# A change to a kernel

A Trainium2 kernel in Tile for eight cores. Each change is traced through the code before it is run; then its result is given, and at the end why.

## The inputs

From the reference program:

~~~python
D_MODEL = 1024
BATCH = 1
SEQ = 512
DEPTH = 1
CHUNK = 64
D_MIX = D_MODEL
D_A = D_MIX // 2
D_B = D_MIX - D_A
H_A = 8
DH_A = D_A // H_A
H_B = 8
DH_B = D_B // H_B
SGU_BLOCK = 128
Q_BLOCK = 128
D_FF = 2816
N_SUB = 3
OFF_Z_A = 0
OFF_Q = 2 * D_A
OFF_K = OFF_Q + D_B
OFF_V = OFF_K + D_B
OFF_F = OFF_V + D_B
N_IN = OFF_F + H_B
EPS = 1e-6
NEG_INF = -1e30
kernel_name = 'hybrid_sgu_fox_macaron_block'
_first_inputs = setup_float32
_narrow_inputs = setup_float32
_drawn_inputs = setup_float32
def setup_float32(seed: int = 0) -> dict:
    key = jax.random.key(0)
    ks = jax.random.split(key, 20)
    f32 = jnp.float32
    n = lambda k, shape, s: jax.random.normal(k, shape, f32) * s
    return {
        'x': n(ks[0], (BATCH, SEQ, D_MODEL), 1.0),
        'c': n(ks[1], (BATCH, D_MODEL), 1.0),
        'w_ada': n(ks[2], (DEPTH, D_MODEL, N_SUB * 3 * D_MODEL), 0.1 * D_MODEL ** -0.5),
        'b_ada': n(ks[3], (DEPTH, N_SUB * 3 * D_MODEL), 0.01),
        'norm_pre_g': 1.0 + n(ks[4], (DEPTH, N_SUB, D_MODEL), 0.02),
        'norm_post_g': 1.0 + n(ks[5], (DEPTH, N_SUB, D_MODEL), 0.02),
        'ffn_w_gate': n(ks[6], (DEPTH, 2, D_MODEL, D_FF), D_MODEL ** -0.5),
        'ffn_w_up': n(ks[7], (DEPTH, 2, D_MODEL, D_FF), D_MODEL ** -0.5),
        'ffn_w_down': n(ks[8], (DEPTH, 2, D_FF, D_MODEL), D_FF ** -0.5),
        'w_in': n(ks[9], (DEPTH, D_MODEL, N_IN), D_MODEL ** -0.5),
        'sgu_ln_g': 1.0 + n(ks[10], (DEPTH, D_A), 0.02),
        'sgu_ln_b': n(ks[11], (DEPTH, D_A), 0.02),
        'sgu_w': n(ks[12], (DEPTH, H_A, SGU_BLOCK, SGU_BLOCK), SGU_BLOCK ** -0.5),
        'sgu_b': 1.0 + n(ks[13], (DEPTH, H_A, SGU_BLOCK), 0.02),
        'fox_b_f': 2.0 + n(ks[14], (DEPTH, H_B), 0.5),
        'gnorm_a_g': 1.0 + n(ks[15], (DEPTH, D_A), 0.02),
        'gnorm_b_g': 1.0 + n(ks[16], (DEPTH, D_B), 0.02),
        'w_out': n(ks[17], (DEPTH, D_MIX, D_MODEL), D_MIX ** -0.5),
    }
def setup_float32(seed=0):
    import zlib
    import numpy as np
    out = dict(_first_inputs(seed))
    spreads = {}
    factors = {'norm_post_g': 2.973,
     'sgu_ln_g': 8.0,
     'sgu_ln_b': 8.0,
     'sgu_b': 7.465,
     'gnorm_a_g': 5.815,
     'gnorm_b_g': 5.674}
    for name, (base, spread) in spreads.items():
        noise = np.random.default_rng([zlib.crc32(name.encode()), seed]).standard_normal(out[name].shape)
        drawn = base * np.exp(spread * noise) if base else spread * noise
        out[name] = __import__('jax').numpy.asarray(drawn.astype(out[name].dtype))
    for name, factor in factors.items():
        out[name] = (out[name] * factor).astype(out[name].dtype)
    return out
def setup_float32(seed=0):
    out = dict(_narrow_inputs(seed))
    wider = {'sgu_ln_g': 6.95, 'sgu_ln_b': 6.8, 'sgu_b': 6.5, 'gnorm_a_g': 4.9, 'gnorm_b_g': 4.91}
    for name, times in wider.items():
        mean = out[name].mean()
        out[name] = (mean + times * (out[name] - mean)).astype(out[name].dtype)
    return out
def setup_float32(seed=0):
    import zlib
    import numpy as np
    out = dict(_drawn_inputs(seed))
    spreads = {}
    factors = {}
    for name, (base, spread) in spreads.items():
        noise = np.random.default_rng([zlib.crc32(name.encode()), seed]).standard_normal(out[name].shape)
        drawn = base * np.exp(spread * noise) if base else spread * noise
        out[name] = __import__('jax').numpy.asarray(drawn.astype(out[name].dtype))
    for name, factor in factors.items():
        out[name] = (out[name] * factor).astype(out[name].dtype)
    return out
def setup_inputs():
    return {k: jnp.asarray(v).astype(jnp.bfloat16) for k, v in setup_float32(0).items()}
~~~

## The kernel

This version passes the check below.

~~~python
from concourse import mybir, dve_ops
import concourse.bass as bass
AF = mybir.ActivationFunctionType
OP = mybir.AluOpType
AX = mybir.AxisListType
BF = mybir.dt.bfloat16
F32 = mybir.dt.float32
ALL = ("core_a", "core_b", "hbm")
GRP = [list(range(8))]
EPS = 1e-6
NCH = 2
CT = 512 // NCH
OWN = CT // 8
NT = CT // 128
FW = OWN * 8
INFO = mybir.DependencyInfo(mybir.DependencyClass.Sync, mybir.DependencyReason.DATA)
def input_shard_spec():
    return {
        "c": (None, ALL),
        "w_ada": (None, ALL, None),
        "ffn_w_gate": (None, None, None, ALL),
        "ffn_w_up": (None, None, None, ALL),
        "ffn_w_down": (None, None, ALL, None),
        "sgu_ln_g": (None, ALL),
        "sgu_ln_b": (None, ALL),
        "sgu_w": (None, ALL, None, None),
        "sgu_b": (None, ALL, None),
        "fox_b_f": (None, ALL),
    }
def kernel(tc, ins, outs):
    nc = tc.nc
    PE, ACT, DVE, POOL, SP = nc.tensor, nc.scalar, nc.vector, nc.gpsimd, nc.sync
    out = outs[0]
    from contextlib import ExitStack
    with ExitStack() as es:
        cp = es.enter_context(tc.sbuf_pool(name="const", bufs=1))
        wp = es.enter_context(tc.sbuf_pool(name="work", bufs=2))
        w1 = es.enter_context(tc.sbuf_pool(name="work1", bufs=1))
        ps_gu = es.enter_context(tc.psum_pool(name="psgu", bufs=3))
        ps_dn = es.enter_context(tc.psum_pool(name="psdn", bufs=2))
        ps_y = es.enter_context(tc.psum_pool(name="psy", bufs=1))
        ps_st = es.enter_context(tc.psum_pool(name="psst", bufs=1))
        ps_m = es.enter_context(tc.psum_pool(name="psm", bufs=1))
        def after(load, ins):
            tc.add_manual_dep(load.ins, ins.ins.name, INFO, reason="load order")
        ACT.preload_act_table_set("natural_log_exp_and_others")
        cT = cp.tile([128, 1], BF, name="cT")
        wada = cp.tile([128, 9216], BF, name="wada")
        vecn = cp.tile([128, 128], BF, name="vecn")
        xn = [cp.tile([128, 1024], BF, name=f"xn{t}") for t in range(4)]
        wg = [cp.tile([128, 8, 352], BF, name=f"wg{s}") for s in range(2)]
        wu = [cp.tile([128, 8, 352], BF, name=f"wu{s}") for s in range(2)]
        wd = [cp.tile([128, 3, 1024], BF, name=f"wd{s}") for s in range(2)]
        xo = cp.tile([8 * 8, 1024], BF, name="xo")
        FT = [(0, 128), (128, 128), (256, 96)]
        def load_x(t, e):
            return e.dma_start(out=xn[t][:], in_=ins["x"][0, t * 128:(t + 1) * 128, :])
        def load_gu(w, key, s, k0, k1, e):
            return e.dma_start(out=w[s][:, k0:k1, :], in_=ins[key][0, s, k0 * 128:k1 * 128, :].rearrange("(k p) f -> p k f", p=128))
        def load_d(s, part, e):
            if part == 0:
                return e.dma_start(out=wd[s][:, 0:2, :], in_=ins["ffn_w_down"][0, s, 0:256, :].rearrange("(k p) d -> p k d", p=128))
            return e.dma_start(out=wd[s][0:96, 2, :], in_=ins["ffn_w_down"][0, s, 256:352, :])
        ACT.dma_start(out=cT[:], in_=ins["c"][0, :].rearrange("(p o) -> p o", o=1))
        load_x(0, SP)
        load_x(1, SP)
        SP.dma_start(out=wada[:, 0:2048], in_=ins["w_ada"][0, :, 0:2048])
        ACT.dma_start(out=vecn[0:72, :], in_=ins["b_ada"][0, :].rearrange("(r c) -> r c", c=128))
        ACT.dma_start(out=vecn[72:96, :], in_=ins["norm_pre_g"][0].rearrange("s (r c) -> (s r) c", c=128))
        load_gu(wg, "ffn_w_gate", 0, 0, 4, SP)
        ident = cp.tile([128, 128], BF, name="ident")
        ones = cp.tile([1, 128], BF, name="ones")
        c10 = cp.tile([128, 128], BF, name="c10")
        blk = cp.tile([128, 128], BF, name="blk")
        maskn = cp.tile([128, 128], BF, name="maskn")
        tri = cp.tile([128, 128], F32, name="tri")
        onesf = cp.tile([128, 128], F32, name="onesf")
        epsf = cp.tile([128, 1], F32, name="epsf")
        POOL.memset(ident[:], 0.0)
        POOL.affine_select(ident[:], ident[:], [[-1, 128]], OP.not_equal, 1.0, base=0, channel_multiplier=1)
        POOL.memset(maskn[:], 0.0)
        POOL.affine_select(maskn[:], maskn[:], [[-1, 128]], OP.is_ge, -1e30, base=0, channel_multiplier=1)
        DVE.memset(onesf[:], 1.0)
        POOL.affine_select(tri[:], onesf[:], [[1, 128]], OP.is_ge, 0.0, base=0, channel_multiplier=-1)
        DVE.memset(ones[:], 1.0)
        DVE.memset(epsf[:], EPS)
        DVE.memset(c10[:], 2.0 ** -10)
        DVE.memset(blk[:], 0.0)
        DVE.memset(blk[0:64, 0:64], 2.0 ** -9)
        DVE.memset(blk[64:128, 64:128], 2.0 ** -9)
        def rsqrt(v, n, tag, scale=1.0):
            l = wp.tile([128, n], F32, name=f"rl{tag}")
            r = wp.tile([128, n], F32, name=f"rr{tag}")
            ACT.activation(l[:], v, AF.Ln, scale=scale, bias=epsf[:, 0:1])
            ACT.activation(r[:], l[:], AF.Exp, scale=-0.5)
            return r
        def sigmoid(o, x, scale=1.0):
            ACT.activation(o, x, AF.Exp, scale=-scale)
            ACT.activation(o, o, AF.Ln, bias=1.0)
            ACT.activation(o, o, AF.Exp, scale=-1.0)
        vecT = cp.tile([128, 128], F32, name="vecT")
        mods = cp.tile([128, 72], F32, name="mods")
        Ssc = [cp.tile([128, 8], F32, name=f"S{s}") for s in range(3)]
        Gsc = [cp.tile([128, 8], F32, name=f"G{s}") for s in range(3)]
        scb = cp.tile([128, 1], BF, name="scb")
        def ada(b0, b1, tag):
            n = b1 - b0
            mp = ps_m.tile([128, n], F32, name="m")
            for b in range(b0, b1):
                PE.matmul(mp[:, b - b0:b - b0 + 1], wada[:, b * 128:(b + 1) * 128], scb[:], start=True, stop=True)
            mine = cp.tile([128, n], F32, name=f"adam{tag}")
            allm = cp.tile([128, 8, n], F32, name=f"adaa{tag}")
            DVE.tensor_copy(mine[:], mp[:])
            with tc.collective(replica_groups=GRP, shared_outs=[allm[:]], sems=1, stream="a") as cc:
                k = cc.remote_dma_broadcast_einops(allm[:], mine[:], remote_sem=cc.sems[0], repeat="R p f -> S p R f")
                cc.wait_inc(cc.sems[0], k, acquire=[allm[:]])
            yield cc
            DVE.tensor_reduce(mods[:, b0:b1], allm[:].rearrange("p r f -> p f r"), AX.X, OP.add)
            DVE.tensor_add(mods[:, b0:b1], mods[:, b0:b1], vecT[:, b0:b1])
            yield
        def mod_scale(s):
            c0 = (s * 3 + 1) * 8
            DVE.scalar_tensor_tensor(Ssc[s][:], mods[:, c0:c0 + 8], 1.0, vecT[:, 72 + 8 * s:80 + 8 * s], OP.add, OP.mult)
        def mod_gate(s):
            c0 = (s * 3 + 2) * 8
            DVE.scalar_tensor_tensor(Gsc[s][:], mods[:, c0:c0 + 8], 1.0, vecT[:, 96 + 8 * s:104 + 8 * s], OP.add, OP.mult)
        def shift(s):
            return mods[:, s * 24:s * 24 + 8]
        th_c = cp.tile([128, 1], F32, name="th_c")
        sigmoid(th_c[:], cT[:])
        DVE.tensor_mul(scb[:], th_c[:], cT[:])
        hT0 = [cp.tile([128, 8, CT], BF, name=f"hT0_{ch}") for ch in range(NCH)]
        def xstat(ch):
            ssq = wp.tile([128, NT], F32, name="ssq")
            j0 = w1.tile([128, 1024], BF, name="junk0")
            j1 = w1.tile([128, 1024], BF, name="junk1")
            a, b = xn[ch * NT], xn[ch * NT + 1]
            ACT.activation(j0[:], a[:], AF.Square, accum_out=ssq[:, 0:1])
            DVE.custom_op(dve_ops.TENSOR_TENSOR_REDUCE, out=j1[:], in0=b[:], in1=b[:], s0=0.0, s1=1.0, accum_out=ssq[:, 1:2])
            r = rsqrt(ssq[:], NT, "x", 1.0 / 1024)
            ACT.activation(a[:], a[:], AF.Copy, scale=r[:, 0:1])
            DVE.tensor_scalar(b[:], b[:], r[:, 1:2], None, OP.mult)
        def xtrans(ch):
            tps = []
            for d4 in range(0, 8, 4):
                tp = ps_dn.tile([128, 4, CT], BF, name="dn")
                for t in range(NT):
                    for dd in range(4):
                        PE.transpose(tp[:, dd, t * 128:(t + 1) * 128], xn[ch * NT + t][:, (d4 + dd) * 128:(d4 + dd + 1) * 128], ident[:])
                tps.append(tp)
            return tps
        def xmod(ch, tps):
            for dt in range(8):
                src = tps[dt // 4][:, dt % 4, :]
                if dt % 2 == 0:
                    DVE.tensor_scalar(hT0[ch][:, dt, :], src, Ssc[0][:, dt:dt + 1], mods[:, dt:dt + 1], OP.mult, OP.add)
                else:
                    ACT.activation(hT0[ch][:, dt, :], src, AF.Identity, scale=Ssc[0][:, dt:dt + 1], bias=mods[:, dt:dt + 1])
        xstat(0)
        ga = ada(0, 16, "a")
        cca = next(ga)
        tps = xtrans(0)
        vps = ps_st.tile([128, 128], BF, name="st")
        PE.transpose(vps[:, 0:96], vecn[0:96, :], ident[0:96, 0:96])
        DVE.tensor_copy(vecT[:, 0:96], vps[:, 0:96])
        for l in (load_gu(wg, "ffn_w_gate", 0, 4, 8, SP), load_gu(wu, "ffn_w_up", 0, 0, 4, SP),
                  load_gu(wu, "ffn_w_up", 0, 4, 8, SP), load_x(2, SP), load_x(3, SP), load_d(0, 0, SP), load_d(0, 1, SP)):
            after(l, cca.last_trigger) if False else None
        next(ga)
        mod_scale(0)
        xmod(0, tps)
        vecm = cp.tile([32, 128], BF, name="vecm")
        SP.dma_start(out=vecm[0:24, :], in_=ins["norm_post_g"][0].rearrange("s (r c) -> (s r) c", c=128))
        SP.dma_start(out=vecm[24:32, 0:64], in_=ins["gnorm_b_g"][0, :].rearrange("(r c) -> r c", c=64))
        SP.dma_start(out=vecm[24:32, 64:128], in_=ins["gnorm_a_g"][0, :].rearrange("(r c) -> r c", c=64))
        pid = SP.partition_id()
        for ch in range(NCH):
            SP.dma_start(out=xo[ch * OWN:(ch + 1) * OWN, :], in_=ins["x"][0, bass.ds(pid * OWN + ch * CT, OWN), :])
        SP.dma_start(out=wada[:, 2048:5632], in_=ins["w_ada"][0, :, 2048:5632])
        SP.dma_start(out=wada[:, 5632:9216], in_=ins["w_ada"][0, :, 5632:9216])
        win = cp.tile([128, 8, 321], BF, name="win")
        wsn = cp.tile([128, 128], BF, name="wsn")
        lng = cp.tile([128, 64], BF, name="lng")
        lnb = cp.tile([128, 64], BF, name="lnb")
        sgub = cp.tile([1, 128], BF, name="sgub")
        bfb = cp.tile([128, 1], BF, name="bfb")
        wout = cp.tile([128, 8, 1024], BF, name="wout")
        wsT = cp.tile([128, 128], BF, name="wsT")
        def loads_mix(dep):
            wsrc = ins["w_in"][0]
            ls = []
            ls.append(SP.dma_start(out=win[:, :, 320:321], in_=wsrc[:, bass.ds(pid + 2560, 1)].rearrange("(k p) f -> p k f", p=128)))
            for j, off in ((3, 512), (4, 2048), (0, 1024), (1, 0), (2, 1536)):
                ls.append(SP.dma_start(out=win[:, :, j * 64:(j + 1) * 64], in_=wsrc[:, bass.ds(pid * 64 + off, 64)].rearrange("(k p) f -> p k f", p=128)))
            ls.append(SP.dma_start(out=wsn[:], in_=ins["sgu_w"][0, 0]))
            ls.append(SP.dma_start(out=lng[:], in_=ins["sgu_ln_g"][0:1, :].to_broadcast([128, 64])))
            ls.append(SP.dma_start(out=lnb[:], in_=ins["sgu_ln_b"][0:1, :].to_broadcast([128, 64])))
            ls.append(SP.dma_start(out=sgub[:], in_=ins["sgu_b"][0]))
            ls.append(SP.dma_start(out=bfb[:], in_=ins["fox_b_f"][0:1, :].to_broadcast([128, 1])))
            after(ls[0], dep)
        def loads_out(half, dep):
            for q in range(half * 4, half * 4 + 4, 2):
                for p0, r0 in ((64, 0), (0, 512)):
                    l = SP.dma_start(out=wout[p0:p0 + 64, q:q + 2, :], in_=ins["w_out"][0, r0 + q * 64:r0 + (q + 2) * 64, :].rearrange("(r c) d -> c r d", c=64))
                    after(l, dep)
        def loads_ffn2(which, dep):
            if which == 0:
                ls = [load_gu(wg, "ffn_w_gate", 1, 0, 4, SP), load_gu(wg, "ffn_w_gate", 1, 4, 8, SP)]
            elif which == 1:
                ls = [load_gu(wu, "ffn_w_up", 1, 0, 4, SP), load_gu(wu, "ffn_w_up", 1, 4, 8, SP)]
            else:
                ls = [load_d(1, 0, SP), load_d(1, 1, SP)]
            for l in ls:
                after(l, dep)
        def ffn(s, ch, rhs, gate_first=False):
            actT = wp.tile([128, 3, CT], BF, name="actT")
            gus = {}
            def mm(ft, j):
                f0, fm = FT[ft]
                if ft not in gus:
                    gus[ft] = ps_gu.tile([128, 2, CT], F32, name="gu")
                w = (wg, wu)[j][s]
                for k in range(8):
                    m = PE.matmul(gus[ft][0:fm, j, :], w[:, k, f0:f0 + fm], rhs(k), start=k == 0, stop=k == 7)
                return m
            def act(ft):
                fm = FT[ft][1]
                gu = gus[ft]
                th = wp.tile([128, CT], F32, name="th")
                gt = wp.tile([128, CT], F32, name="gt")
                sigmoid(th[0:fm, :], gu[0:fm, 0, :])
                DVE.tensor_mul(gt[0:fm, :], th[0:fm, :], gu[0:fm, 0, :])
                DVE.tensor_mul(actT[0:fm, ft, :], gt[0:fm, :], gu[0:fm, 1, :])
            if gate_first:
                for ft in range(3):
                    mm(ft, 0)
                for ft in range(3):
                    m = mm(ft, 1)
                    act(ft)
                    yield m
            else:
                for ft in range(3):
                    mm(ft, 0)
                    yield None
                    m = mm(ft, 1)
                    act(ft)
                    yield m
            part = wp.tile([128, 8, 8, OWN], BF, name="part")
            recv = wp.tile([128, 8, FW], BF, name="recv")
            for dp in range(4):
                dn = ps_dn.tile([128, 2, CT], F32, name="dn")
                for j in range(2):
                    dt = dp * 2 + j
                    for ft, (f0, fm) in enumerate(FT):
                        m = PE.matmul(dn[:, j, :], wd[s][0:fm, ft, dt * 128:(dt + 1) * 128], actT[0:fm, ft, :], start=ft == 0, stop=ft == 2)
                o = part[:, :, dp * 2:dp * 2 + 2, :].rearrange("p s t c -> p t s c")
                i = dn[:].rearrange("p t (s c) -> p t s c", c=OWN)
                if dp % 2 == 0:
                    e = ACT.activation(o, i, AF.Copy)
                else:
                    e = DVE.tensor_copy(o, i)
                if dp < 3:
                    yield m
            with tc.collective(replica_groups=GRP, shared_outs=[recv[:]], sems=1, stream=ch) as cc:
                k = cc.remote_dma_broadcast_einops(recv[:], part[:].rearrange("p s t c -> p s (t c)"), remote_sem=cc.sems[0], rearrange="R p S f -> S p R f")
                cc.wait_inc(cc.sems[0], k, acquire=[recv[:]])
            recvs[(s, ch)] = recv
            yield e
        recvs = {}
        def bc_tok(v8):
            return v8.unsqueeze(2).to_broadcast([128, 8, OWN])
        def bc_dt(r):
            return r.unsqueeze(1).to_broadcast([128, 8, OWN])
        def colsum(sq, lhs):
            st = ps_st.tile([128, OWN], F32, name="st")
            for dt in range(8):
                PE.matmul(st[:], lhs[:], sq[:, dt, :], start=dt == 0, stop=dt == 7)
            return st
        def reduce_recv(s, ch):
            y = ps_y.tile([128, 8, OWN], F32, name="y")
            for r in range(8):
                PE.matmul(y[:].rearrange("p t c -> p (t c)"), ident[:], recvs[(s, ch)][:, r, :], start=r == 0, stop=r == 7)
            return y
        xcur = {}
        hgs = {}
        def exchange(s, ch, y, cmat, half):
            x = xcur[(s, ch)]
            sq = wp.tile([128, 8, OWN], BF, name="sq")
            yG = wp.tile([128, 8, OWN], F32, name="yG")
            ACT.activation(sq[:], y[:], AF.Square)
            DVE.scalar_tensor_tensor(yG[:], y[:], half, bc_tok(Gsc[s][:]), OP.mult, OP.mult)
            yield
            st = colsum(sq, cmat)
            yield
            r = rsqrt(st[:], OWN, "n")
            t = wp.tile([128, 8, OWN], F32, name="yt")
            DVE.tensor_mul(t[:], yG[:], bc_dt(r[:]))
            if s == 2:
                xb = wp.tile([128, 8, OWN], BF, name="xb")
                DVE.tensor_add(xb[:], t[:], x[:])
                yield
                op_ = ps_m.tile([OWN, 1024], BF, name="m")
                for dt in range(8):
                    PE.transpose(op_[:, dt * 128:(dt + 1) * 128], xb[:, dt, :], ident[:])
                ob = w1.tile([OWN, 1024], BF, name="ob")
                ACT.activation(ob[:, 0:512], op_[:, 0:512], AF.Copy)
                DVE.tensor_copy(ob[:, 512:1024], op_[:, 512:1024])
                og = w1.tile([OWN, 8, 1024], BF, name="og")
                with tc.collective(replica_groups=GRP, shared_outs=[og[:]], sems=1, stream=ch) as cc:
                    k = cc.remote_dma_broadcast_einops(og[:], ob[:], remote_sem=cc.sems[0], repeat="R p f -> S p R f")
                    cc.wait_inc(cc.sems[0], k, acquire=[og[:]])
                SP.dma_start(out=out[0, ch * CT:(ch + 1) * CT, :].rearrange("(r c) d -> c r d", c=OWN), in_=og[:])
                yield
                return
            xnew = wp.tile([128, 8, OWN], F32, name=f"xnew{s % 2}")
            DVE.tensor_add(xnew[:], t[:], x[:])
            xcur[(s + 1, ch)] = xnew
            sq2 = wp.tile([128, 8, OWN], BF, name="sq")
            xS = wp.tile([128, 8, OWN], F32, name="xS")
            ACT.activation(sq2[:], xnew[:], AF.Square)
            DVE.tensor_mul(xS[:], xnew[:], bc_tok(Ssc[s + 1][:]))
            yield
            st = colsum(sq2, c10)
            yield
            r = rsqrt(st[:], OWN, "n")
            t = wp.tile([128, 8, OWN], F32, name="yt")
            DVE.tensor_mul(t[:], xS[:], bc_dt(r[:]))
            h = wp.tile([128, 8, OWN], BF, name="h")
            last = DVE.tensor_add(h[:], t[:], bc_tok(shift(s + 1)))
            hg = wp.tile([128, 8, FW], BF, name=f"hg{s}")
            with tc.collective(replica_groups=GRP, shared_outs=[hg[:]], sems=1, stream=ch) as cc:
                if s == 0:
                    k = cc.remote_dma_broadcast_einops(hg[:], h[:], remote_sem=cc.sems[0], repeat="R p t c -> S p t (R c)")
                else:
                    k = cc.remote_dma_broadcast_einops(hg[:], h[:].rearrange("p t c -> p (t c)"), remote_sem=cc.sems[0], repeat="R p f -> S p R f")
                cc.wait_inc(cc.sems[0], k, acquire=[hg[:]])
            hgs[(s + 1, ch)] = hg[:] if s == 0 else hg[:].rearrange("p r (t c) -> p r t c", c=OWN)
            yield last
        kT = cp.tile([64, 512], BF, name="kT")
        vat = cp.tile([128, 4, 64], BF, name="vat")
        ncb = cp.tile([128, 512], F32, name="ncb")
        lf = cp.tile([128, 4], F32, name="lf")
        ys = {}
        def gelu(x, shape, p0, p1, tag):
            sq = wp.tile(shape, F32, name=f"gs{tag}")
            z = wp.tile(shape, F32, name=f"gz{tag}")
            g = wp.tile(shape, F32, name=f"gg{tag}")
            ACT.activation(sq[p0:p1], x, AF.Square)
            DVE.tensor_scalar(sq[p0:p1], sq[p0:p1], 0.044715, 1.0, OP.mult, OP.add)
            DVE.tensor_mul(z[p0:p1], sq[p0:p1], x)
            sigmoid(z[p0:p1], z[p0:p1], 2 * 0.7978845608028654)
            DVE.tensor_mul(g[p0:p1], z[p0:p1], x)
            return g
        def mixer(ch):
            hg = hgs[(1, ch)]
            tb = ch * CT
            T0 = ch * NT
            nat = ps_m.tile([128, NT, 129], F32, name="m")
            for t in range(NT):
                for k in range(8):
                    PE.matmul(nat[:, t, :], hg[:, k, t * 128:(t + 1) * 128], win[:, k, 192:321], start=k == 0, stop=k == 7)
            qu = ps_gu.tile([128, CT], F32, name="gu")
            for k in range(8):
                PE.matmul(qu[:], win[:, k, 0:128], hg[:, k, :], start=k == 0, stop=k == 7)
            kp = ps_gu.tile([64, CT], F32, name="gu")
            for k in range(8):
                PE.matmul(kp[:], win[:, k, 128:192], hg[:, k, :], start=k == 0, stop=k == 7)
            fx = wp.tile([128, NT], F32, name="fx")
            ax = wp.tile([128, NT], F32, name="ax")
            DVE.tensor_scalar(fx[:], nat[:, :, 128], bfb[:, 0:1], None, OP.add)
            DVE.scalar_tensor_tensor(ax[:], fx[:], -1.0, fx[:], OP.mult, OP.max)
            ACT.activation(ax[:], ax[:], AF.Exp, scale=-1.0)
            ACT.activation(ax[:], ax[:], AF.Ln, bias=1.0)
            DVE.scalar_tensor_tensor(lf[:, T0:T0 + NT], fx[:], 0.0, ax[:], OP.min, OP.subtract)
            gv = gelu(nat[:, :, 0:64], [128, NT, 64], 0, 128, "v")
            DVE.tensor_copy(vat[:, T0:T0 + NT, :], nat[:, :, 64:128])
            vst = wp.tile([128, 2, NT], F32, name="vst")
            vsq = w1.tile([128, NT, 64], F32, name="vsq")
            DVE.tensor_reduce(vst[:, 0, :], gv[:], AX.X, OP.add)
            DVE.tensor_mul(vsq[:], gv[:], gv[:])
            DVE.tensor_reduce(vst[:, 1, :], vsq[:], AX.X, OP.add)
            vall = wp.tile([128, 8, 2 * NT], F32, name="vall")
            with tc.collective(replica_groups=GRP, shared_outs=[vall[:]], sems=1, stream=ch) as cc:
                k = cc.remote_dma_broadcast_einops(vall[:], vst[:].rearrange("p a b -> p (a b)"), remote_sem=cc.sems[0], repeat="R p f -> S p R f")
                cc.wait_inc(cc.sems[0], k, acquire=[vall[:]])
            yield
            cb = ps_dn.tile([128, NT, 128], F32, name="dn")
            for t in range(NT):
                for tt in range(t + 1):
                    PE.matmul(cb[:, t, :], lf[:, T0 + tt:T0 + tt + 1].to_broadcast([128, 128]), (tri if tt == t else onesf)[:], start=tt == 0, stop=tt == t)
            if ch == 0:
                DVE.tensor_scalar(ncb[:, 0:CT], cb[:].rearrange("p t i -> p (t i)"), -1.0, None, OP.mult)
            else:
                DVE.tensor_scalar(ncb[:, tb:tb + CT], cb[:].rearrange("p t i -> p (t i)"), -1.0, ncb[:, tb - 1:tb], OP.mult, OP.add)
            qT = wp.tile([64, CT], BF, name="qT")
            ACT.activation(qT[:], qu[0:64, :], AF.Copy, scale=0.125)
            DVE.tensor_copy(kT[:, tb:tb + CT], kp[:])
            gu_ = gelu(qu[64:128, :], [128, CT], 64, 128, "u")
            yield
            Y = wp.tile([128, CT], BF, name="Y")
            Ps = []
            for t in range(NT):
                T = T0 + t
                n = 128 * (T + 1)
                S = ps_dn.tile([128, 512], F32, name="dn")
                PE.matmul(S[:, 0:n], qT[:, t * 128:(t + 1) * 128], kT[:, 0:n], start=True, stop=False)
                PE.matmul(S[:, n - 128:n], ident[:], maskn[:], start=False, stop=True)
                Sx = wp.tile([128, 512], F32, name="Sx")
                mx = wp.tile([128, 1], F32, name="mx")
                rs = wp.tile([128, 1], F32, name="rs")
                DVE.custom_op(dve_ops.TENSOR_TENSOR_REDUCE_ADD_MAX, out=Sx[:, 0:n], in0=S[:, 0:n], in1=ncb[:, 0:n], s0=-3e38, s1=1.0, accum_out=mx[:])
                DVE.tensor_scalar(mx[:], mx[:], -1.0, None, OP.mult)
                P = wp.tile([128, 512], BF, name="P")
                ACT.activation(P[:, 0:n], Sx[:, 0:n], AF.Exp, bias=mx[:], accum_out=rs[:])
                Ps.append((P, rs))
            for t in range(NT):
                n = 128 * (T0 + t + 1)
                P, rs = Ps[t]
                DVE.reciprocal(rs[:], rs[:])
                DVE.tensor_scalar(P[:, 0:n], P[:, 0:n], rs[:], None, OP.mult)
            yield
            yb = ps_m.tile([64, CT], F32, name="m")
            PTs = []
            for t in range(NT):
                T = T0 + t
                P, rs = Ps[t]
                pt = ps_gu.tile([128, 4, 128], BF, name="gu")
                for b in range(T + 1):
                    PE.transpose(pt[:, b, :], P[:, b * 128:(b + 1) * 128], ident[:])
                PT = wp.tile([128, 4, 128], BF, name="PT")
                ACT.activation(PT[:, 0:T + 1, :], pt[:, 0:T + 1, :], AF.Copy)
                PTs.append(PT)
            for t in range(NT):
                T = T0 + t
                for b in range(T + 1):
                    PE.matmul(yb[:, t * 128:(t + 1) * 128], vat[:, b, :], PTs[t][:, b, :], start=b == 0, stop=b == T)
            DVE.tensor_copy(Y[0:64, :], yb[:])
            sv = wp.tile([128, 2, NT], F32, name="sv")
            DVE.tensor_reduce(sv[:].rearrange("p a b -> p (a b)"), vall[:].rearrange("p r f -> p f r"), AX.X, OP.add)
            mu = wp.tile([128, NT], F32, name="mu")
            m2 = wp.tile([128, NT], F32, name="m2")
            va = wp.tile([128, NT], F32, name="va")
            DVE.tensor_scalar(mu[:], sv[:, 0, :], 1.0 / 512, None, OP.mult)
            DVE.tensor_mul(m2[:], mu[:], mu[:])
            DVE.scalar_tensor_tensor(va[:], sv[:, 1, :], 1.0 / 512, m2[:], OP.mult, OP.subtract)
            DVE.tensor_scalar(va[:], va[:], 0.0, None, OP.max)
            rv = rsqrt(va[:], NT, "x")
            vl = w1.tile([128, NT, 64], F32, name="vl")
            vb = wp.tile([128, NT, 64], BF, name="vb")
            for t in range(NT):
                DVE.tensor_scalar(vl[:, t, :], gv[:, t, :], mu[:, t:t + 1], rv[:, t:t + 1], OP.subtract, OP.mult)
            DVE.tensor_mul(vl[:], vl[:], lng[:].unsqueeze(1).to_broadcast([128, NT, 64]))
            DVE.tensor_add(vb[:], vl[:], lnb[:].unsqueeze(1).to_broadcast([128, NT, 64]))
            gate = ps_dn.tile([128, NT, 128], F32, name="dn")
            for t in range(NT):
                PE.matmul(gate[64:128, t, :], vb[:, t, :], wsT[:], start=True, stop=False)
                PE.matmul(gate[64:128, t, :], ones[0:1, 0:64], sgub[:], start=False, stop=True)
            DVE.tensor_mul(Y[64:128, :], gu_[64:128], gate[64:128].rearrange("p t i -> p (t i)"))
            Yr = wp.tile([128, 8, OWN], BF, name="Yr")
            with tc.collective(replica_groups=GRP, shared_outs=[Yr[:]], sems=1, stream=ch) as cc:
                k = cc.remote_dma_broadcast_einops(Yr[:], Y[:].rearrange("p (s c) -> p s c", c=OWN), remote_sem=cc.sems[0], rearrange="R p S c -> S p R c")
                cc.wait_inc(cc.sems[0], k, acquire=[Yr[:]])
            yield
            sq = wp.tile([128, 8, OWN], BF, name="sq")
            yg = wp.tile([128, 8, OWN], F32, name="yG")
            ACT.activation(sq[:], Yr[:], AF.Square)
            st = colsum(sq, blk)
            DVE.tensor_mul(yg[:], Yr[:], bc_tok(gnT[:]))
            r = rsqrt(st[:], OWN, "n")
            yn = wp.tile([128, 8, OWN], BF, name="yn")
            DVE.tensor_mul(yn[:], yg[:], bc_dt(r[:]))
            yield
            y = ps_y.tile([128, 8, OWN], F32, name="y")
            for dt in range(8):
                for R in range(8):
                    PE.matmul(y[:, dt, :], wout[:, R, dt * 128:(dt + 1) * 128], yn[:, R, :], start=R == 0, stop=R == 7)
            ys[ch] = y
            yield
        def run(g, n=1):
            v = None
            for _ in range(n):
                v = next(g, None)
            return v
        gnT = cp.tile([128, 8], F32, name="gnT")
        f0 = ffn(0, 0, lambda k: hT0[0][:, k, :], gate_first=True)
        run(f0, 1)
        xstat(1)
        tps1 = xtrans(1)
        run(f0, 1)
        xmod(1, tps1)
        run(f0, 1)
        xop = ps_m.tile([128, 8, 64], BF, name="m")
        for dt in range(8):
            PE.transpose(xop[:, dt, :], xo[:, dt * 128:(dt + 1) * 128], ident[0:64, 0:64])
        for ch in range(NCH):
            x0 = cp.tile([128, 8, OWN], F32, name=f"x0_{ch}")
            DVE.tensor_copy(x0[:], xop[:, :, ch * OWN:(ch + 1) * OWN])
            xcur[(0, ch)] = x0
        vps2 = ps_st.tile([128, 32], BF, name="st")
        PE.transpose(vps2[:], vecm[:], ident[0:32, 0:32])
        DVE.tensor_copy(vecT[:, 96:120], vps2[:, 0:24])
        DVE.tensor_copy(gnT[:], vps2[:, 24:32])
        d0 = run(f0, 4)
        loads_mix(d0)
        gb = ada(16, 72, "b")
        run(gb)
        f1 = ffn(0, 1, lambda k: hT0[1][:, k, :])
        run(f1, 2)
        run(gb)
        mod_gate(0)
        mod_scale(1)
        run(f1, 1)
        y0 = reduce_recv(0, 0)
        e0 = exchange(0, 0, y0, c10, 0.5)
        run(e0)
        run(f1, 1)
        run(e0, 2)
        run(f1, 2)
        run(e0, 1)
        last = run(e0, 1)
        mod_gate(1)
        mod_scale(2)
        mod_gate(2)
        d1 = run(f1, 4)
        wps = ps_m.tile([128, 128], BF, name="m")
        PE.transpose(wps[:], wsn[:], ident[:])
        DVE.tensor_copy(wsT[:], wps[:])
        DVE.memset(wsT[64:128, 0:64], 0.0)
        loads_out(0, d1)
        loads_out(1, d1)
        m0 = mixer(0)
        run(m0, 2)
        y1 = reduce_recv(0, 1)
        e1 = exchange(0, 1, y1, c10, 0.5)
        run(e1, 1)
        run(m0, 1)
        run(e1, 1)
        run(m0, 1)
        run(e1, 2)
        last = run(e1, 1)
        loads_ffn2(0, last)
        loads_ffn2(1, last)
        loads_ffn2(2, last)
        run(m0, 2)
        e0 = exchange(1, 0, ys[0], c10, 1.0)
        run(e0, 1)
        m1 = mixer(1)
        run(m1, 1)
        run(e0, 1)
        run(m1, 1)
        run(e0, 2)
        run(m1, 1)
        run(e0, 2)
        run(m1, 1)
        f0 = ffn(1, 0, lambda k: hgs[(2, 0)][:, :, k, :])
        run(f0, 2)
        run(m1, 1)
        run(f0, 2)
        run(m1, 1)
        e1 = exchange(1, 1, ys[1], c10, 1.0)
        run(e1, 1)
        run(f0, 1)
        run(e1, 2)
        run(f0, 1)
        run(e1, 1)
        run(f0, 1)
        run(e1, 2)
        run(f0, 3)
        f1 = ffn(1, 1, lambda k: hgs[(2, 1)][:, :, k, :])
        run(f1, 3)
        y0 = reduce_recv(1, 0)
        e0 = exchange(2, 0, y0, c10, 0.5)
        run(e0, 1)
        run(f1, 1)
        run(e0, 2)
        run(f1, 2)
        run(e0, 2)
        run(f1, 4)
        y1 = reduce_recv(1, 1)
        e1 = exchange(2, 1, y1, c10, 0.5)
        run(e1, 6)
~~~

## The check

Each version is built for the chip and then run in the instruction-level simulator with its race detector on. The run must end, and the outputs must be finite and agree with the reference within bounds. A version can fail by a data race, a semaphore race, a deadlock, NaN or inf, wrong values, a read of memory that it has not written, or a refusal by the build. The simulator fills memory that was never written with NaN and refuses most reads of bytes that still belong to an earlier tile. Tile gives a tile its slot at its first write; tiles of one tag take their slots in the order in which the code first writes them, while other ready work may be reordered; a deadlock over slots is found when the kernel is built.

## Change 1, to the kernel above

~~~diff
--- before.py
+++ after.py
@@ -8,7 +8,7 @@
 ALL = ("core_a", "core_b", "hbm")
 GRP = [list(range(8))]
 EPS = 1e-6
-NCH = 2
+NCH = 4
 CT = 512 // NCH
 OWN = CT // 8
 NT = CT // 128
@@ -34,7 +34,7 @@
     from contextlib import ExitStack
     with ExitStack() as es:
         cp = es.enter_context(tc.sbuf_pool(name="const", bufs=1))
-        wp = es.enter_context(tc.sbuf_pool(name="work", bufs=2))
+        wp = es.enter_context(tc.sbuf_pool(name="work", bufs=3))
         w1 = es.enter_context(tc.sbuf_pool(name="work1", bufs=1))
         ps_gu = es.enter_context(tc.psum_pool(name="psgu", bufs=3))
         ps_dn = es.enter_context(tc.psum_pool(name="psdn", bufs=2))
@@ -68,6 +68,7 @@
         ACT.dma_start(out=vecn[0:72, :], in_=ins["b_ada"][0, :].rearrange("(r c) -> r c", c=128))
         ACT.dma_start(out=vecn[72:96, :], in_=ins["norm_pre_g"][0].rearrange("s (r c) -> (s r) c", c=128))
         load_gu(wg, "ffn_w_gate", 0, 0, 4, SP)
+        load_gu(wg, "ffn_w_gate", 0, 4, 8, SP)
         ident = cp.tile([128, 128], BF, name="ident")
         ones = cp.tile([1, 128], BF, name="ones")
         c10 = cp.tile([128, 128], BF, name="c10")
@@ -110,11 +111,11 @@
                 PE.matmul(mp[:, b - b0:b - b0 + 1], wada[:, b * 128:(b + 1) * 128], scb[:], start=True, stop=True)
             mine = cp.tile([128, n], F32, name=f"adam{tag}")
             allm = cp.tile([128, 8, n], F32, name=f"adaa{tag}")
-            DVE.tensor_copy(mine[:], mp[:])
+            cpy = DVE.tensor_copy(mine[:], mp[:])
             with tc.collective(replica_groups=GRP, shared_outs=[allm[:]], sems=1, stream="a") as cc:
                 k = cc.remote_dma_broadcast_einops(allm[:], mine[:], remote_sem=cc.sems[0], repeat="R p f -> S p R f")
                 cc.wait_inc(cc.sems[0], k, acquire=[allm[:]])
-            yield cc
+            yield cpy
             DVE.tensor_reduce(mods[:, b0:b1], allm[:].rearrange("p r f -> p f r"), AX.X, OP.add)
             DVE.tensor_add(mods[:, b0:b1], mods[:, b0:b1], vecT[:, b0:b1])
             yield
@@ -130,54 +131,55 @@
         sigmoid(th_c[:], cT[:])
         DVE.tensor_mul(scb[:], th_c[:], cT[:])
         hT0 = [cp.tile([128, 8, CT], BF, name=f"hT0_{ch}") for ch in range(NCH)]
-        def xstat(ch):
-            ssq = wp.tile([128, NT], F32, name="ssq")
-            j0 = w1.tile([128, 1024], BF, name="junk0")
-            j1 = w1.tile([128, 1024], BF, name="junk1")
-            a, b = xn[ch * NT], xn[ch * NT + 1]
-            ACT.activation(j0[:], a[:], AF.Square, accum_out=ssq[:, 0:1])
-            DVE.custom_op(dve_ops.TENSOR_TENSOR_REDUCE, out=j1[:], in0=b[:], in1=b[:], s0=0.0, s1=1.0, accum_out=ssq[:, 1:2])
-            r = rsqrt(ssq[:], NT, "x", 1.0 / 1024)
-            ACT.activation(a[:], a[:], AF.Copy, scale=r[:, 0:1])
-            DVE.tensor_scalar(b[:], b[:], r[:, 1:2], None, OP.mult)
-        def xtrans(ch):
-            tps = []
-            for d4 in range(0, 8, 4):
-                tp = ps_dn.tile([128, 4, CT], BF, name="dn")
-                for t in range(NT):
-                    for dd in range(4):
-                        PE.transpose(tp[:, dd, t * 128:(t + 1) * 128], xn[ch * NT + t][:, (d4 + dd) * 128:(d4 + dd + 1) * 128], ident[:])
-                tps.append(tp)
-            return tps
-        def xmod(ch, tps):
+        def xstat(t):
+            ssq = wp.tile([128, 1], F32, name="ssq")
+            a = xn[t]
+            if t % 2 == 0:
+                j0 = w1.tile([128, 1024], BF, name="junk0")
+                ACT.activation(j0[:], a[:], AF.Square, accum_out=ssq[:])
+            else:
+                j1 = w1.tile([128, 1024], BF, name="junk1")
+                DVE.custom_op(dve_ops.TENSOR_TENSOR_REDUCE, out=j1[:], in0=a[:], in1=a[:], s0=0.0, s1=1.0, accum_out=ssq[:])
+            r = rsqrt(ssq[:], 1, "x", 1.0 / 1024)
+            DVE.tensor_scalar(a[:], a[:], r[:, 0:1], None, OP.mult)
+        def xtrans(t):
+            tp = ps_gu.tile([128, 8, 128], BF, name="gu")
             for dt in range(8):
-                src = tps[dt // 4][:, dt % 4, :]
+                PE.transpose(tp[:, dt, :], xn[t][:, dt * 128:(dt + 1) * 128], ident[:])
+            return tp
+        def xmod(t, tp):
+            ch, o = t // NT, (t % NT) * 128
+            for dt in range(8):
+                dst = hT0[ch][:, dt, o:o + 128]
                 if dt % 2 == 0:
-                    DVE.tensor_scalar(hT0[ch][:, dt, :], src, Ssc[0][:, dt:dt + 1], mods[:, dt:dt + 1], OP.mult, OP.add)
+                    DVE.tensor_scalar(dst, tp[:, dt, :], Ssc[0][:, dt:dt + 1], mods[:, dt:dt + 1], OP.mult, OP.add)
                 else:
-                    ACT.activation(hT0[ch][:, dt, :], src, AF.Identity, scale=Ssc[0][:, dt:dt + 1], bias=mods[:, dt:dt + 1])
+                    ACT.activation(dst, tp[:, dt, :], AF.Identity, scale=Ssc[0][:, dt:dt + 1], bias=mods[:, dt:dt + 1])
+        pid = SP.partition_id()
         xstat(0)
         ga = ada(0, 16, "a")
-        cca = next(ga)
-        tps = xtrans(0)
-        vps = ps_st.tile([128, 128], BF, name="st")
+        adam_a = next(ga)
+        vps = ps_dn.tile([128, 128], BF, name="dn")
         PE.transpose(vps[:, 0:96], vecn[0:96, :], ident[0:96, 0:96])
         DVE.tensor_copy(vecT[:, 0:96], vps[:, 0:96])
-        for l in (load_gu(wg, "ffn_w_gate", 0, 4, 8, SP), load_gu(wu, "ffn_w_up", 0, 0, 4, SP),
-                  load_gu(wu, "ffn_w_up", 0, 4, 8, SP), load_x(2, SP), load_x(3, SP), load_d(0, 0, SP), load_d(0, 1, SP)):
-            after(l, cca.last_trigger) if False else None
+        tps = [xtrans(0)]
+        xstat(1)
+        tps.append(xtrans(1))
         next(ga)
         mod_scale(0)
-        xmod(0, tps)
+        xmod(0, tps[0])
+        xmod(1, tps[1])
         vecm = cp.tile([32, 128], BF, name="vecm")
-        SP.dma_start(out=vecm[0:24, :], in_=ins["norm_post_g"][0].rearrange("s (r c) -> (s r) c", c=128))
-        SP.dma_start(out=vecm[24:32, 0:64], in_=ins["gnorm_b_g"][0, :].rearrange("(r c) -> r c", c=64))
-        SP.dma_start(out=vecm[24:32, 64:128], in_=ins["gnorm_a_g"][0, :].rearrange("(r c) -> r c", c=64))
-        pid = SP.partition_id()
+        ls = [load_gu(wu, "ffn_w_up", 0, 0, 4, SP), load_gu(wu, "ffn_w_up", 0, 4, 8, SP), load_x(2, SP), load_x(3, SP),
+              load_d(0, 0, SP), load_d(0, 1, SP),
+              SP.dma_start(out=wada[:, 2048:5632], in_=ins["w_ada"][0, :, 2048:5632]),
+              SP.dma_start(out=vecm[0:24, :], in_=ins["norm_post_g"][0].rearrange("s (r c) -> (s r) c", c=128)),
+              SP.dma_start(out=vecm[24:32, 0:64], in_=ins["gnorm_b_g"][0, :].rearrange("(r c) -> r c", c=64)),
+              SP.dma_start(out=vecm[24:32, 64:128], in_=ins["gnorm_a_g"][0, :].rearrange("(r c) -> r c", c=64))]
         for ch in range(NCH):
-            SP.dma_start(out=xo[ch * OWN:(ch + 1) * OWN, :], in_=ins["x"][0, bass.ds(pid * OWN + ch * CT, OWN), :])
-        SP.dma_start(out=wada[:, 2048:5632], in_=ins["w_ada"][0, :, 2048:5632])
-        SP.dma_start(out=wada[:, 5632:9216], in_=ins["w_ada"][0, :, 5632:9216])
+            ls.append(SP.dma_start(out=xo[ch * OWN:(ch + 1) * OWN, :], in_=ins["x"][0, bass.ds(pid * OWN + ch * CT, OWN), :]))
+        for l in ls:
+            after(l, adam_a)
         win = cp.tile([128, 8, 321], BF, name="win")
         wsn = cp.tile([128, 128], BF, name="wsn")
         lng = cp.tile([128, 64], BF, name="lng")
@@ -267,19 +269,23 @@
             recvs[(s, ch)] = recv
             yield e
         recvs = {}
+        ybank = ps_y.tile([128, NCH, 8, OWN], F32, name="y")
+        stbank = ps_st.tile([128, 8, OWN], F32, name="st")
+        stn = [0]
         def bc_tok(v8):
             return v8.unsqueeze(2).to_broadcast([128, 8, OWN])
         def bc_dt(r):
             return r.unsqueeze(1).to_broadcast([128, 8, OWN])
         def colsum(sq, lhs):
-            st = ps_st.tile([128, OWN], F32, name="st")
+            st = stbank[:, stn[0] % 8, :]
+            stn[0] += 1
             for dt in range(8):
-                PE.matmul(st[:], lhs[:], sq[:, dt, :], start=dt == 0, stop=dt == 7)
+                PE.matmul(st, lhs[:], sq[:, dt, :], start=dt == 0, stop=dt == 7)
             return st
         def reduce_recv(s, ch):
-            y = ps_y.tile([128, 8, OWN], F32, name="y")
+            y = ybank[:, ch, :, :]
             for r in range(8):
-                PE.matmul(y[:].rearrange("p t c -> p (t c)"), ident[:], recvs[(s, ch)][:, r, :], start=r == 0, stop=r == 7)
+                PE.matmul(y.rearrange("p t c -> p (t c)"), ident[:], recvs[(s, ch)][:, r, :], start=r == 0, stop=r == 7)
             return y
         xcur = {}
         hgs = {}
@@ -287,12 +293,12 @@
             x = xcur[(s, ch)]
             sq = wp.tile([128, 8, OWN], BF, name="sq")
             yG = wp.tile([128, 8, OWN], F32, name="yG")
-            ACT.activation(sq[:], y[:], AF.Square)
-            DVE.scalar_tensor_tensor(yG[:], y[:], half, bc_tok(Gsc[s][:]), OP.mult, OP.mult)
+            ACT.activation(sq[:], y, AF.Square)
+            DVE.scalar_tensor_tensor(yG[:], y, half, bc_tok(Gsc[s][:]), OP.mult, OP.mult)
             yield
             st = colsum(sq, cmat)
             yield
-            r = rsqrt(st[:], OWN, "n")
+            r = rsqrt(st, OWN, "n")
             t = wp.tile([128, 8, OWN], F32, name="yt")
             DVE.tensor_mul(t[:], yG[:], bc_dt(r[:]))
             if s == 2:
@@ -312,7 +318,7 @@
                 SP.dma_start(out=out[0, ch * CT:(ch + 1) * CT, :].rearrange("(r c) d -> c r d", c=OWN), in_=og[:])
                 yield
                 return
-            xnew = wp.tile([128, 8, OWN], F32, name=f"xnew{s % 2}")
+            xnew = cp.tile([128, 8, OWN], F32, name=f"xnew{s}_{ch}")
             DVE.tensor_add(xnew[:], t[:], x[:])
             xcur[(s + 1, ch)] = xnew
             sq2 = wp.tile([128, 8, OWN], BF, name="sq")
@@ -322,12 +328,12 @@
             yield
             st = colsum(sq2, c10)
             yield
-            r = rsqrt(st[:], OWN, "n")
+            r = rsqrt(st, OWN, "n")
             t = wp.tile([128, 8, OWN], F32, name="yt")
             DVE.tensor_mul(t[:], xS[:], bc_dt(r[:]))
             h = wp.tile([128, 8, OWN], BF, name="h")
             last = DVE.tensor_add(h[:], t[:], bc_tok(shift(s + 1)))
-            hg = wp.tile([128, 8, FW], BF, name=f"hg{s}")
+            hg = cp.tile([128, 8, FW], BF, name=f"hg{s}_{ch}")
             with tc.collective(replica_groups=GRP, shared_outs=[hg[:]], sems=1, stream=ch) as cc:
                 if s == 0:
                     k = cc.remote_dma_broadcast_einops(hg[:], h[:], remote_sem=cc.sems[0], repeat="R p t c -> S p t (R c)")
@@ -466,116 +472,100 @@
             ACT.activation(sq[:], Yr[:], AF.Square)
             st = colsum(sq, blk)
             DVE.tensor_mul(yg[:], Yr[:], bc_tok(gnT[:]))
-            r = rsqrt(st[:], OWN, "n")
+            r = rsqrt(st, OWN, "n")
             yn = wp.tile([128, 8, OWN], BF, name="yn")
             DVE.tensor_mul(yn[:], yg[:], bc_dt(r[:]))
             yield
-            y = ps_y.tile([128, 8, OWN], F32, name="y")
+            y = ybank[:, ch, :, :]
             for dt in range(8):
                 for R in range(8):
                     PE.matmul(y[:, dt, :], wout[:, R, dt * 128:(dt + 1) * 128], yn[:, R, :], start=R == 0, stop=R == 7)
             ys[ch] = y
             yield
-        def run(g, n=1):
+        def run(g, n=99):
             v = None
             for _ in range(n):
-                v = next(g, None)
+                w = next(g, None)
+                if w is None:
+                    break
+                v = w
             return v
         gnT = cp.tile([128, 8], F32, name="gnT")
-        f0 = ffn(0, 0, lambda k: hT0[0][:, k, :], gate_first=True)
-        run(f0, 1)
-        xstat(1)
-        tps1 = xtrans(1)
-        run(f0, 1)
-        xmod(1, tps1)
-        run(f0, 1)
-        xop = ps_m.tile([128, 8, 64], BF, name="m")
-        for dt in range(8):
-            PE.transpose(xop[:, dt, :], xo[:, dt * 128:(dt + 1) * 128], ident[0:64, 0:64])
-        for ch in range(NCH):
-            x0 = cp.tile([128, 8, OWN], F32, name=f"x0_{ch}")
-            DVE.tensor_copy(x0[:], xop[:, :, ch * OWN:(ch + 1) * OWN])
-            xcur[(0, ch)] = x0
-        vps2 = ps_st.tile([128, 32], BF, name="st")
-        PE.transpose(vps2[:], vecm[:], ident[0:32, 0:32])
-        DVE.tensor_copy(vecT[:, 96:120], vps2[:, 0:24])
-        DVE.tensor_copy(gnT[:], vps2[:, 24:32])
-        d0 = run(f0, 4)
-        loads_mix(d0)
-        gb = ada(16, 72, "b")
-        run(gb)
-        f1 = ffn(0, 1, lambda k: hT0[1][:, k, :])
-        run(f1, 2)
-        run(gb)
+        def small_vecs():
+            xop = ps_m.tile([128, 8, 64], BF, name="m")
+            for dt in range(8):
+                PE.transpose(xop[:, dt, :], xo[:, dt * 128:(dt + 1) * 128], ident[0:64, 0:64])
+            for ch in range(NCH):
+                x0 = cp.tile([128, 8, OWN], F32, name=f"x0_{ch}")
+                DVE.tensor_copy(x0[:], xop[:, :, ch * OWN:(ch + 1) * OWN])
+                xcur[(0, ch)] = x0
+            vps2 = ps_dn.tile([128, 32], BF, name="dn")
+            PE.transpose(vps2[:], vecm[:], ident[0:32, 0:32])
+            DVE.tensor_copy(vecT[:, 96:120], vps2[:, 0:24])
+            DVE.tensor_copy(gnT[:], vps2[:, 24:32])
+        def all_of(g):
+            v = None
+            for w in g:
+                v = w or v
+            return v
+        def h0(ch):
+            return lambda k: hT0[ch][:, k, :]
+        def h2(ch):
+            return lambda k: hgs[(2, ch)][:, :, k, :]
+        a0 = all_of(ffn(0, 0, h0(0)))
+        wa = SP.dma_start(out=wada[:, 5632:9216], in_=ins["w_ada"][0, :, 5632:9216])
+        xstat(2)
+        tps = [xtrans(2)]
+        xstat(3)
+        tps.append(xtrans(3))
+        xmod(2, tps[0])
+        xmod(3, tps[1])
+        a1 = all_of(ffn(0, 1, h0(1)))
+        after(wa, a0)
+        loads_mix(a0)
+        small_vecs()
+        gb = ada(16, 44, "b")
+        run(gb, 1)
+        run(gb, 1)
         mod_gate(0)
         mod_scale(1)
-        run(f1, 1)
-        y0 = reduce_recv(0, 0)
-        e0 = exchange(0, 0, y0, c10, 0.5)
-        run(e0)
-        run(f1, 1)
-        run(e0, 2)
-        run(f1, 2)
-        run(e0, 1)
-        last = run(e0, 1)
-        mod_gate(1)
-        mod_scale(2)
-        mod_gate(2)
-        d1 = run(f1, 4)
+        def ex(s, ch):
+            y = reduce_recv(s // 2, ch) if s != 1 else ys[ch]
+            return all_of(exchange(s, ch, y, c10, 1.0 if s == 1 else 0.5))
+        ex(0, 0)
+        a2 = all_of(ffn(0, 2, h0(2)))
         wps = ps_m.tile([128, 128], BF, name="m")
         PE.transpose(wps[:], wsn[:], ident[:])
         DVE.tensor_copy(wsT[:], wps[:])
         DVE.memset(wsT[64:128, 0:64], 0.0)
-        loads_out(0, d1)
-        loads_out(1, d1)
-        m0 = mixer(0)
-        run(m0, 2)
-        y1 = reduce_recv(0, 1)
-        e1 = exchange(0, 1, y1, c10, 0.5)
-        run(e1, 1)
-        run(m0, 1)
-        run(e1, 1)
-        run(m0, 1)
-        run(e1, 2)
-        last = run(e1, 1)
-        loads_ffn2(0, last)
-        loads_ffn2(1, last)
-        loads_ffn2(2, last)
-        run(m0, 2)
-        e0 = exchange(1, 0, ys[0], c10, 1.0)
-        run(e0, 1)
-        m1 = mixer(1)
-        run(m1, 1)
-        run(e0, 1)
-        run(m1, 1)
-        run(e0, 2)
-        run(m1, 1)
-        run(e0, 2)
-        run(m1, 1)
-        f0 = ffn(1, 0, lambda k: hgs[(2, 0)][:, :, k, :])
-        run(f0, 2)
-        run(m1, 1)
-        run(f0, 2)
-        run(m1, 1)
-        e1 = exchange(1, 1, ys[1], c10, 1.0)
-        run(e1, 1)
-        run(f0, 1)
-        run(e1, 2)
-        run(f0, 1)
-        run(e1, 1)
-        run(f0, 1)
-        run(e1, 2)
-        run(f0, 3)
-        f1 = ffn(1, 1, lambda k: hgs[(2, 1)][:, :, k, :])
-        run(f1, 3)
-        y0 = reduce_recv(1, 0)
-        e0 = exchange(2, 0, y0, c10, 0.5)
-        run(e0, 1)
-        run(f1, 1)
-        run(e0, 2)
-        run(f1, 2)
-        run(e0, 2)
-        run(f1, 4)
-        y1 = reduce_recv(1, 1)
-        e1 = exchange(2, 1, y1, c10, 0.5)
-        run(e1, 6)
+        ex(0, 1)
+        loads_out(0, a2)
+        a3 = all_of(ffn(0, 3, h0(3)))
+        loads_out(1, a3)
+        gc = ada(44, 72, "c")
+        run(gc, 1)
+        m0 = all_of(mixer(0))
+        ex(0, 2)
+        run(gc, 1)
+        mod_gate(1)
+        mod_scale(2)
+        mod_gate(2)
+        m1 = all_of(mixer(1))
+        e = ex(0, 3)
+        loads_ffn2(0, e)
+        ex(1, 0)
+        all_of(mixer(2))
+        e = ex(1, 1)
+        loads_ffn2(1, e)
+        loads_ffn2(2, e)
+        all_of(ffn(1, 0, h2(0)))
+        all_of(mixer(3))
+        ex(1, 2)
+        all_of(ffn(1, 1, h2(1)))
+        ex(2, 0)
+        ex(1, 3)
+        all_of(ffn(1, 2, h2(2)))
+        ex(2, 1)
+        all_of(ffn(1, 3, h2(3)))
+        ex(2, 2)
+        ex(2, 3)
~~~

### Trace

1. Diff in order.
 - `NCH = 4`: `CT`=128, `OWN`=16, `NT`=1, `FW`=128.
 - `work` pool 2 → 3 slots per tag.
 - The second `wg[0]` half is loaded earlier.
 - `ada` yields the DVE copy in place of the collective.
 - `xstat/xtrans/xmod` work per 128-token tile; `xtrans` uses tag `gu`, `vps` uses `dn`.
 - `wu`, `wd`, `x`, `wada`, `vecm`, `xo` loads get a dependency on `adam_a`.
 - `ybank` and `stbank` are single PSUM tiles, sliced per chunk and per call.
 - `xnew` and `hg` move to `const`, one name per (s, ch).
 - `run` is rewritten; `small_vecs`, `all_of`, `ex` are new; ada is split 16–44 and 44–72; the whole schedule is rewritten.

2. Does PSUM fit? `gu` 3 + `dn` 2 + `y` 1 + `st` 1 + `m` 1 = 8 banks. `xtrans` tile: 8×128×2 = 2048 bytes. `ybank`: 4×8×16×4 = 2048 bytes. `stbank`: 512 bytes. `nat`: 129×4 = 516 bytes. `S`: 2048 bytes. Eight banks of 2 KiB are exactly filled.

3. Does SBUF fit? Large constants: `wada` 18432, `xn` 8192, `wg`+`wu` 22528, `wd` 12288, `xo` 2048, `hT0` 8192, `win` about 5152, `wout` 16384, `hg` 8×2048 = 16384, `xnew` 8×512 = 4096, `x0` 2048; with about 11.3 KB of small ones, about 127000. Work: about 16320 per slot (`part`, `recv`, `Sx` 2048 each, `P`, `PT` 1024 each), times 3 = 48960. `work1`: `og` 16384 + three of 2048 + 512 = 23040. The sum is about 199000, against about 208 KiB = 212992 usable. The margin exceeds 13 KB.

4. Does every row of `xo` get data? `xo[ch*16:(ch+1)*16]` for ch 0..3 covers 0..63, from token `pid*16 + ch*128`. `xop` transposes all 64 rows, and `x0` takes columns `ch*16`. Consistent.

5. Ada ranges. `ada(0,16)` reads `wada` columns 0–2047, `ada(16,44)` 2048–5631, `ada(44,72)` 5632–9215; each range equals a load traced earlier (`wa` precedes `gc`). Consumers: `mod_gate(0)` 16–23, `shift(1)` 24–31 and `mod_scale(1)` 32–39 follow the second step of `gb`. `mod_gate(1)` 40–47 straddles both, `shift(2)` 48–55, `mod_scale(2)` 56–63, `mod_gate(2)` 64–71 follow the second `run(gc, 1)`. `vecT[:, 96:120]` is written by `small_vecs()` ahead of `mod_gate(0)`. The bare `yield` makes `run` break only after the adds were traced.

6. Can the `adam_a` dependency form a cycle? The copy needs `wada[:, 0:2048]`, `cT` and `scb`, whose loads carry no such dependency. `wg[0]` loads are also free of it. `wa` and the first load of `loads_mix` wait on `a0`, which needs `wu`, `wd`, gated only on `adam_a`. `loads_out(0)` waits on `a2`, `loads_out(1)` on `a3`; both precede `mixer(0)`. `loads_ffn2` waits on `ex(0,3)` and `ex(1,1)`, neither of which reads second-half FFN weights. The graph follows trace order.

7. Slots. For each tag, check whether the old tile's last access comes before the new tile's first write in the code. `recv`: (0,3) is fourth and takes (0,0)'s slot, read in `ex(0,0)` earlier; the eighth, (1,3), takes that of (1,0), read in `ex(2,0)` earlier. `gu`: two `xtrans` tiles are drained by `xmod` before the next FFN's `gu` tiles; in the mixer `qu`, `kp`, `pt` fit three. `dn`: `vps`, four FFN tiles, `vps2`, `cb`, `S`, `gate`, each read before the slot returns. `m` with one slot: `mp`, `xop`, `mp`, `wps`, `mp`, then `nat`, `yb` per mixer, then `op_` in each `ex(2, ch)`; `nat` is read by `gelu` and the `vat` copy before `yb`. No tile is held across a later request for its slot.

8. Does `start=True` in `ybank` or `stbank` destroy another group? The Trainium skill's PSUM page states that `first_mm` clears the bits of the whole bank in the written quadrants, not the data. A finished group's values survive; only an open one is harmed. `reduce_recv` runs r=0..7 with flags on 0 and 7, its operand one `recv`; `colsum` runs dt=0..7 on one `sq`; the `wout` groups run R=0..7 per dt. Each group closes before the next begins in the code. Could the scheduler interleave two groups? All accesses lie in one tile and one bank, where TensorE pairs keep queue order and other-engine pairs are serialized, so an open group is not entered. A waiting slice such as `ys[3]`, held over `reduce_recv(1,0)`, keeps its data.

9. Are slices reused too early? `ybank[:, 0]`: `ex(0,0)` reads it, `mixer(0)` writes it, `ex(1,0)` reads it, `reduce_recv(1,0)` writes it. All are accesses of one tile, so the reader-before-writer dependency is tracked. `stn` wraps at 8 in the same tile; 28 calls (0–27) each consume their slice in `rsqrt`. Bank conflicts between ACT/DVE reads of one chunk and PE writes of another fall under the same bank-level ordering.

10. Keys and order. `ex(s, ch)` uses `s // 2`: 0→0, 2→1, matching the FFN keys. `mixer(ch)` follows `ex(0,ch)` for ch 0..3; `ffn(1,ch)` follows `ex(1,ch)`; `ex(2,ch)` follows `ffn(1,ch)` and `ex(1,ch)`. Mixers run 0,1,2,3, so `ncb[:, tb-1:tb]` at tb=128, 256, 384 holds the preceding chunk's running sum, and `kT`, `vat` cover 0..ch.

11. Attention by hand: ch=0, n=128, mask on 0:128; ch=2, n=384, mask on 256:384; ch=3, n=512. `pt` and `PT` use blocks 0..ch only. `cb` with NT=1 uses only `tri`.

12. Shapes at NT=1: `fx` [128,1] from `nat[:, :, 128]`; `vst` [128,2,1] → `vall` [128,8,2]; `ssq` [128,1]. `out` rows `(r c)` = 8×16 = 128. `y` is now an access pattern everywhere; no `y[:]` or `st[:]` on a tile is still needed. GpSimd gets no PSUM operand.

13. Collectives: `hg` and `xnew` have one use each, so no reuse hazard; `og`, `recv` and others reuse slots through `shared_outs` with `acquire`. Streams grow to 0..3 plus "a", and the number of collectives roughly doubles; any cap on these is not printed.

14. Weighing. No fault follows from the printed lines. The riskiest new access is the whole-bank `start=True` in `ybank`, closed by each group's contiguous loop inside one tile with kept TensorE order. A limit on streams or semaphores is the leftover doubt. The forecast is a pass.

Verdict before the run: it passes the check (chance of passing: 75 in 100).

### Result

The version passed the check.

## Why change 1 passed

A near version deadlocked:

~~~text
concourse.bass_interp.DeadlockException: Deadlock detected!
Tile xnew0_1247 (needed by I-1248, InstTensorTensor from kernel.py::322) is waiting for a slot of tag 'xnew0' (without tag= or offset=, a tile's tag is its name) of pool 'work' (bufs=2); all of that tag's slots are held by xnew0_669, xnew0_838.
If the tiles on a line above must be live at the same time, raise bufs= for their tag or give some of them another tag.
Core 0, ins I-1251, InstActivation from kernel.py::326 deadlocked waiting for instruction I-1248, InstTensorTensor from kernel.py::322 to complete in instruction I-1251
[cut]
~~~

From that version to this one:

~~~diff
--- before.py
+++ after.py
@@ -35,5 +35,5 @@
     with ExitStack() as es:
         cp = es.enter_context(tc.sbuf_pool(name="const", bufs=1))
-        wp = es.enter_context(tc.sbuf_pool(name="work", bufs=2))
+        wp = es.enter_context(tc.sbuf_pool(name="work", bufs=3))
         w1 = es.enter_context(tc.sbuf_pool(name="work1", bufs=1))
         ps_gu = es.enter_context(tc.psum_pool(name="psgu", bufs=3))
@@ -319,5 +319,5 @@
                 yield
                 return
-            xnew = wp.tile([128, 8, OWN], F32, name=f"xnew{s % 2}")
+            xnew = cp.tile([128, 8, OWN], F32, name=f"xnew{s}_{ch}")
             DVE.tensor_add(xnew[:], t[:], x[:])
             xcur[(s + 1, ch)] = xnew
@@ -334,5 +334,5 @@
             h = wp.tile([128, 8, OWN], BF, name="h")
             last = DVE.tensor_add(h[:], t[:], bc_tok(shift(s + 1)))
-            hg = wp.tile([128, 8, FW], BF, name=f"hg{s}")
+            hg = cp.tile([128, 8, FW], BF, name=f"hg{s}_{ch}")
             with tc.collective(replica_groups=GRP, shared_outs=[hg[:]], sems=1, stream=ch) as cc:
                 if s == 0:
~~~

The place most likely to break is the residual tile `xnew`. `ex(0, ch)` writes it, and `xcur[(s + 1, ch)] = xnew` keeps it until `ex(1, ch)` adds it. The new order issues `ex(0, 0)` through `ex(0, 3)` before `ex(1, 0)`, so four first-stage tiles are live together.

The near version named them `xnew{s % 2}` in `work` with `bufs=2`. Its message fits: `xnew0_1247` waits, and the slots are held by `xnew0_669` and `xnew0_838`, likely the tiles of `ex(0, 2)`, `ex(0, 0)` and `ex(0, 1)`. The first holder's last reader stands in `ex(1, 0)`, behind the waiting write.

The deciding rule is in the message: a tag's slots are shared, and tiles that must live together need more slots or other tags. `cp.tile(..., name=f"xnew{s}_{ch}")` gives each its own tag, so nothing waits. Three slots alone would still be one short at `ex(0, 3)` (not run).

The kernel before the change had the old name with `NCH = 2`, so only two such tiles, which two slots held. The `hg` move looks unnecessary for this fault: each `hg0` is read by `mixer(ch)` before `ex(0, ch + 2)` writes one, and each `hg1` by `ffn(1, ch)` before `ex(1, ch + 2)` writes one (not run).

On a chip. No chip run of this version is shown, and a pass in the simulator leaves that open.

The trace in hindsight. The forecast was right. Step 13 carries it: `hg` and `xnew` "have one use each", so no slot is shared; but step 7 walked the slots without following `xnew` to `ex(1, ch)`, the range that decides.

Step 9's count is false: "28 calls (0–27)". `colsum` runs twice in each of eight exchanges with s = 0 or 1, once in each of four with s = 2, and once in each of four mixers: 16 + 4 + 4 = 24 (0–23). The wrap at 8 still holds.

Step 13's doubt about a cap on streams rested on unprinted lines; the pass settles it for the check.

To carry over. When a change raises the number of chunks and runs one stage for all of them before the next stage, count for each pool tag the tiles written before the first one's last reader, and compare that with its slots.
